# A change to a kernel

A Trainium2 kernel in raw Bass. Each change is traced through the code before it is run; then its result is given, and at the end why.

## The inputs

From the reference program:

~~~python
D_MODEL = 1024
BATCH = 1
SEQ = 512
DEPTH = 4
CHUNK = 64
N_META = 16
N_MIXERS = 3
N_POOL_LAYERS = (DEPTH + 2) // 3
N_DIFF_LAYERS = (DEPTH + 1) // 3
N_CONV_LAYERS = DEPTH // 3
POOL_WINDOWS = (2, 4, 8, 16)
POOL_GROUP = D_MODEL // len(POOL_WINDOWS)
DA_HEADS = 8
DA_HEAD_DIM = D_MODEL // (2 * DA_HEADS)
Q_BLOCK = 128
REL_BUCKETS = 32
REL_MAX_DIST = 128
CONV_WIDTH = 31
FFN_HIDDEN = ((8 * D_MODEL + 3 * 256 - 1) // (3 * 256)) * 256
RMS_EPS = 1e-6
LN_EPS = 1e-5
SUBLN_EPS = 1e-5
kernel_name = 'hybrid_pool_diffattn_conformer_trunk'
_drawn_inputs = setup_inputs
def setup_inputs(seed: int = 0) -> dict:
    key = jax.random.key(seed)
    ks = jax.random.split(key, 32)
    D, F = D_MODEL, FFN_HIDDEN
    return {
        'x': _normal(ks[0], (BATCH, SEQ, D), 1.0),
        'meta_tokens': _normal(ks[1], (N_META, D), 1.0),
        'norm_mix_g': 1.0 + _normal(ks[2], (DEPTH, D), 0.05),
        'norm_ffn_g': 1.0 + _normal(ks[3], (DEPTH, D), 0.05),
        'final_norm_g': 1.0 + _normal(ks[4], (D,), 0.05),
        'rel_bias_table': _normal(ks[5], (REL_BUCKETS, DA_HEADS), 0.5),
        'pool_w': _normal(ks[6], (N_POOL_LAYERS, len(POOL_WINDOWS), POOL_GROUP, POOL_GROUP), POOL_GROUP ** -0.5),
        'pool_b': _normal(ks[7], (N_POOL_LAYERS, D), 0.02),
        'pool_scale': 0.5 + _normal(ks[8], (N_POOL_LAYERS, D), 0.05),
        'attn_w_qkv': _normal(ks[9], (N_DIFF_LAYERS, D, 3 * D), D ** -0.5),
        'attn_w_o': _normal(ks[10], (N_DIFF_LAYERS, D, D), D ** -0.5),
        'attn_lambda_q1': _normal(ks[11], (N_DIFF_LAYERS, DA_HEAD_DIM), 0.1),
        'attn_lambda_k1': _normal(ks[12], (N_DIFF_LAYERS, DA_HEAD_DIM), 0.1),
        'attn_lambda_q2': _normal(ks[13], (N_DIFF_LAYERS, DA_HEAD_DIM), 0.1),
        'attn_lambda_k2': _normal(ks[14], (N_DIFF_LAYERS, DA_HEAD_DIM), 0.1),
        'attn_subln_g': 1.0 + _normal(ks[15], (N_DIFF_LAYERS, 2 * DA_HEAD_DIM), 0.05),
        'conv_w_in': _normal(ks[16], (N_CONV_LAYERS, D, 2 * D), D ** -0.5),
        'conv_b_in': _normal(ks[17], (N_CONV_LAYERS, 2 * D), 0.02),
        'conv_dw_w': _normal(ks[18], (N_CONV_LAYERS, CONV_WIDTH, D), CONV_WIDTH ** -0.5),
        'conv_dw_b': _normal(ks[19], (N_CONV_LAYERS, D), 0.02),
        'conv_ln_g': 1.0 + _normal(ks[20], (N_CONV_LAYERS, D), 0.05),
        'conv_ln_b': _normal(ks[21], (N_CONV_LAYERS, D), 0.02),
        'conv_w_out': _normal(ks[22], (N_CONV_LAYERS, D, D), D ** -0.5),
        'conv_b_out': _normal(ks[23], (N_CONV_LAYERS, D), 0.02),
        'ffn_w_gate': _normal(ks[24], (DEPTH, D, F), D ** -0.5),
        'ffn_w_up': _normal(ks[25], (DEPTH, D, F), D ** -0.5),
        'ffn_w_down': _normal(ks[26], (DEPTH, F, D), F ** -0.5),
    }
def setup_inputs(seed=0):
    import zlib
    import numpy as np
    out = dict(_drawn_inputs(seed))
    spreads = {}
    factors = {'conv_b_in': 6.062, 'conv_dw_b': 3.624, 'conv_ln_b': 6.416, 'conv_b_out': 4.35}
    for name, (base, spread) in spreads.items():
        noise = np.random.default_rng([zlib.crc32(name.encode()), seed]).standard_normal(out[name].shape)
        drawn = base * np.exp(spread * noise) if base else spread * noise
        out[name] = __import__('jax').numpy.asarray(drawn.astype(out[name].dtype))
    for name, factor in factors.items():
        out[name] = (out[name] * factor).astype(out[name].dtype)
    return out
~~~

## The kernel

This version passes the check below. Parts that the changes do not touch are left out, as marked.

~~~python
import itertools
import math
from contextlib import ExitStack
import numpy as np
import concourse.bass as bass
from concourse import mybir
F32 = mybir.dt.float32
F32R = mybir.dt.float32r
I32 = mybir.dt.int32
ALU = mybir.AluOpType
ACT = mybir.ActivationFunctionType
ds = bass.ds
P = 128
# ... lines 14 to 16 left out
TOK = META + SEQ
HALF = TOK // 2
NB = D // P
PAIRS = NB // 2
NF = 2816 // P
# ... lines 22 to 34 left out
EDGE = max(WINDOWS)
CUT = 2 * P
OVER = CUT - EDGE + 1
TILES = 5
LAST = 32
Z_PARTS = TILES + 1
TILE_STARTS = (0, P, OVER, OVER + P, TOK - LAST)
TILE_ROWS = (P, P, P, TOK - LAST - OVER - P, LAST)
# ... lines 43 to 48 left out
QT = SEQ // P
# ... lines 50 to 52 left out
SLOTS = 4
# ... lines 54 to 57 left out
LAST_F = 2 * LAST_PAIRS
# ... lines 59 to 77 left out
REL0 = -(TOK - 1)
REL_N = P - REL0
REL_PITCH = 656
BIAS0 = META + 3 * P
# ... lines 82 to 87 stand in the diff
(H_IN, H_POOL0, H_FFN0, H_ATTN, H_FFN1, H_CONV, H_FFN2, H_POOL3) = range(8)
(Y_POOL0, Y_FFN0, Y_ATTN, Y_FFN1, Y_CONV, Y_FFN2, Y_POOL3, Y_FFN3) = range(8)
ROOTS = (R_FFN0, R_ATTN, R_FFN1, R_FFN2, R_FFN3)
def t5_bucket(rel):
# ... lines 92 to 106 left out
def plan():
    cols, first = [], {}
    def phase(name, sizes):
        first[name] = len(cols)
        cols.extend(sizes)
        assert len(cols) % SLOTS == 0
# ... lines 113 to 138 left out
class Memory:
    def __init__(self, nc, ctx):
# ... lines 141 to 143 left out
        ctx.enter_context(nc.sbuf_tensor("arena", [P, words], F32))
# ... lines 145 to 148 left out
        self.w_raw = new("w_raw", [P, SLOTS, SLOT])
        self.w_hi = new("w_hi", [P, SLOTS, SLOT], F32R)
        self.w_lo = new("w_lo", [P, SLOTS, SLOT], F32R)
        self.ident = new("ident", [P, P])
        self.ones = new("ones", [P, P])
        self.ones_r = new("ones_r", [P, P], F32R)
        self.vec = new("vec", [P, NB * ROWS])
# ... lines 156 to 158 left out
        self.tok_x = new("tok_x", [P, 8])
# ... lines 160 to 166 left out
        self.pool_bs = new("pool_bs", [P, 2, NB])
# ... lines 168 to 178 left out
        self.vec_rows = new("vec_rows", [ROWS, D])
        self.x_rows = new("x_rows", [P, TILES, D])
# ... lines 181 to 183 left out
        self.row_squares = new("row_squares", [P, TILES, D])
# ... lines 185 to 272 left out
        self.vec_hi = new("vec_hi", [P, NB * ROWS], F32R)
        self.vec_lo = new("vec_lo", [P, NB * ROWS], F32R)
# ... lines 275 to 279 left out
        self.tap_lo = new("tap_lo", [P, 2, LAST_TAPS + 2, GROUP], F32R)
        new = Placer(nc, t_at, t_lo_at)
        self.out_rows = new("out_rows", [P, QT, D])
        self.gain_rows = new("gain_rows", [P, D])
# ... lines 284 to 289 stand in the diff
        self.rel_once_out = sem("rel_once_out")
        self.rel_out = sem("rel_out")
        self.bias_in = sem("bias_in")
        self.gain_in = sem("gain_in")
        self.out_done = sem("out_done")
        self.vec_zeroed = sem("vec_zeroed")
        self.vec_ready = sem("vec_ready")
        self.consts_ready = sem("consts_ready")
        self.rel_ready = sem("rel_ready")
        self.rows_turned = sem("rows_turned")
# ... lines 300 to 310 left out
        self.token_sums = sem("token_sums")
# ... lines 312 to 324 left out
        self.tok_cleared = sem("tok_cleared")
# ... lines 326 to 335 left out
        self.vec_bias_ready = sem("vec_bias_ready")
# ... lines 337 to 345 left out
        self.turned = sem("turned")
# ... lines 347 to 451 left out
def trunk(nc, a, out):
    cols, first = plan()
    tiles = len(cols)
    ctx = ExitStack()
    with ctx:
        m = Memory(nc, ctx)
        s = Semaphores(lambda name: ctx.enter_context(nc.semaphore(name)))
        x_in = [ctx.enter_context(nc.semaphore(f"x_in{i}")) for i in range(TILES)]
        raw_in = [ctx.enter_context(nc.semaphore(f"raw_in{i}")) for i in range(SLOTS)]
        ps = ctx.enter_context(nc.psum_tensor("ps", [P, 8, 512], F32))
# ... lines 462 to 464 left out
        def vec_col(row, block):
            return m.vec[:, ds(block * ROWS + row, 1)]
# ... lines 467 to 472 left out
        raw_flat = m.w_raw[:, :, :].rearrange("p s c -> p (s c)")
# ... lines 474 to 487 left out
        def pair_of(layer, q):
            return FFN_PAIRS * layer + q
        def raw_count(layer, q):
# ... lines 491 to 496 stand in the diff
            sp.dma_start(m.x_rows[0:META, 0, :], a["meta_tokens"]).then_inc(x_in[0], 16)
            sp.dma_start(m.x_rows[META:P, 0, :], a["x"][0, 0:P - META, :]).then_inc(x_in[0], 16)
# ... lines 499 to 506 stand in the diff
                sp.dma_start(m.vec_rows[row:row + n, :], a[name]).then_inc(s.vec_in, 16)
            sp.dma_start(m.vec_rows[ROW_CONV_IN:ROW_CONV_IN + 2, :],
                         a["conv_b_in"].rearrange("o (r n) -> (o r) n", r=2)).then_inc(s.vec_in, 16)
            for t, n in ((0, 16), (16, TAPS - 16)):
                sp.dma_start(m.vec_rows[ROW_DW + t:ROW_DW + t + n, :], a["conv_dw_w"][0, t:t + n, :]).then_inc(s.vec_in, 16)
            sp.dma_start(m.vec_rows[ROW_SUBLN:ROW_SUBLN + 1, 0:P], a["attn_subln_g"]).then_inc(s.vec_in, 16)
            def load(off, i, per, src, at_col, width):
                slot = off % SLOTS
                sp.dma_start(m.w_raw[:, slot, at_col:at_col + width].rearrange("p (k c) -> p k c", k=src.shape[1]),
                             src).then_inc(raw_in[slot], 16)
            def free(off, i, per):
                if off >= SLOTS:
                    sp.wait_ge(s.lo_ready, off + i * per - SLOTS + 1)
# ... lines 520 to 528 stand in the diff
                    for c in range(4):
                        free(t0 + c, i, 4)
                        load(t0 + c, i, 4, columns((w0, w1)[c % 2], 0, D, i * (2 * P) + (c // 2) * P), 0, SLOT)
            def load_out(name, w, split, per_round):
                t0 = first[name]
                per = per_round * len(split)
                with sp.Fori(0, NB // per_round) as i:
                    for c in range(per):
                        k0, n = sum(split[:c % len(split)]), split[c % len(split)]
                        free(t0 + c, i, per)
                        load(t0 + c, i, per, columns(w, k0 * P, n * P, i * (per_round * P) + (c // len(split)) * P),
                             0, n * P)
            def load_ffn(layer):
                wg, wu, wd = (a[name][layer] for name in ("ffn_w_gate", "ffn_w_up", "ffn_w_down"))
                part0, down0 = first[f"part{layer}"], first[f"down{layer}"]
                def load_product_pair(i, q):
                    f0 = HEAD_F + 2 * q
                    for slot, (w, f) in enumerate(((wg, f0 + 1), (wg, f0), (wu, f0 + 1), (wu, f0))):
                        if q in (0, 2 * MID_PARTS):
                            sp.wait_ge(s.lo_ready, i * 4 + (part0 + 2 * q + slot + 1))
                        else:
                            sp.wait_ge(s.op_lo, i * 12 + 3 * (2 * pair_of(layer, q) - 1 + slot // 2))
                        load(slot, 0, 4, columns(w, 0, D, i * (4 * P) + f * P), 0, SLOT)
                def load_part(i, j):
                    for c in range(4):
                        if j == 0:
                            free(part0 + c, 0, 4)
                        else:
                            sp.wait_ge(s.op_lo, i * 12 + 3 * (2 * pair_of(layer, 2 * j) - 1 + c // 2))
                        rows = wd[0:4 * P, :] if j == 0 else wd[ds(i * (4 * P) + 4 * j * P, 4 * P), :]
                        load(c, 0, 4, rows[:, c * 2 * P:(c + 1) * 2 * P].rearrange("(k p) c -> p k c", p=P), 0, SLOT)
# ... lines 560 to 567 left out
                for d in range(NB if layer < 3 else LAST_F):
                    if d < 4:
                        sp.wait_ge(s.op_lo, 3 * (2 * pair_of(layer, FFN_PAIRS) - 1 + d // 2))
# ... lines 571 to 574 left out
                    else:
                        row = (NF - LAST_F + d) * P
                        load(d, 0, 4, wd[row:row + P, :].rearrange("(o p) c -> p o c", o=1), 0, SLOT)
            load_pool("pool0", 0)
            for n, name in enumerate(("attn_lambda_q1", "attn_lambda_k1", "attn_lambda_q2", "attn_lambda_k2")):
                sp.dma_start(m.lam_rows[:, n, :], a[name].to_broadcast([P, HEAD_DIM])).then_inc(s.lam_in, 16)
            with nc.allow_non_contiguous_dma(reason="256 values, once"):
                sp.dma_start(m.table[:, :], a["rel_bias_table"].rearrange("b h -> h b")).then_inc(s.table_in, 16)
# ... lines 583 to 585 left out
            with sp.Fori(0, HEADS) as i:
                for c, (k0, n, c0) in enumerate(((0, 8, 0), (0, 8, D), (0, 4, 2 * D), (4, 4, 2 * D))):
                    free(t0 + c, i, 4)
                    load(t0 + c, i, 4, columns(w, k0 * P, n * P, i * P + c0), 0, n * P)
            t0 = first["attn_out"]
            w = a["attn_w_o"][0]
            with sp.Fori(0, 2) as i:
                for c in range(4):
                    free(t0 + c, i, 4)
                    load(t0 + c, i, 4, columns(w, 0, EARLY * P, i * (4 * P) + c * P), 0, EARLY * P)
            for c in range(LATE_TILES):
                free(t0 + NB + c, 0, 0)
                load(t0 + NB + c, 0, 0, w[EARLY * P:D, c * 2 * P:(c + 1) * 2 * P].rearrange("(k p) c -> p k c", p=P), 0, 512)
# ... lines 599 to 605 left out
            sp.wait_ge(s.products, 2 * PRODUCTS * pair_of(3, FFN_PAIRS))
            sp.dma_start(m.gain_rows[:, :], a["final_norm_g"].rearrange("(o n) -> o n", o=1).to_broadcast([P, D]))\
                .then_inc(s.gain_in, 16)
            for i in range(QT):
                for ready, c in ((s.first_ready, 0), (s.second_ready, SEQ)):
                    sp.wait_ge(ready, i + 1)
                    sp.dma_start(out[0, i * P:(i + 1) * P, c:c + SEQ], m.out_rows[:, i, c:c + SEQ]).then_inc(s.out_done, 16)
# ... lines 613 to 619 stand in the diff
            pool.memset(m.ident[:, :], 0.0)
            pool.memset(m.ones[:, :], 1.0)
            pool.drain()
            pool.affine_select(out=m.ident[:, :], in_=m.ident[:, :], compare_op=ALU.not_equal, fill=1.0, base=0,
# ... lines 624 to 626 left out
            for g, win in enumerate(WINDOWS):
# ... lines 628 to 630 left out
            for g, win in enumerate(WINDOWS):
# ... lines 632 to 639 left out
            for at in (BAND0, FIRST0):
                for g, win in enumerate(WINDOWS):
# ... lines 642 to 645 left out
            diagonal = m.ident[:, :].rearrange("p (o c) -> p o c", o=1).to_broadcast([P, 4, P])
# ... lines 647 to 650 left out
            def sum_squares(r, hn):
                wait(pool, s.token_sums, r)
# ... lines 653 to 747 left out
            def add_raw(c):
                for n in range(2):
                    slot = (first["conv_in"] + 2 + n) % SLOTS if c % 2 == 0 else (first["conv_in"] + n) % SLOTS
                    pool.wait_ge(s.negated, 2 * c + n - 1)
                    pool.dma_start(m.w_lo[:, slot, :], m.w_raw[:, slot, :], accum_op=ALU.add).then_inc(s.lo_added[n], 16)
# ... lines 753 to 784 left out
        def _(pe):
# ... lines 786 to 794 left out
            def sum_tokens(r, starts=(0, 128, 256, 384, TOK - P), bank=7):
                pe.wait_ge(s.sumsq_ready, NB * (pool_sums(r) + 1))
                for n, t in enumerate(starts):
# ... lines 798 to 802 left out
                mm.then_inc(s.token_sums, 1)
            def sum_squares(square, hf):
# ... lines 805 to 808 left out
                mm.then_inc((s.ln_sums, s.token_sums)[hf], 1)
            def sum_channels(r):
# ... lines 811 to 814 left out
                mm.then_inc(s.token_sums, 1)
# ... lines 816 to 819 left out
                                   start=True, stop=True)
                mm.then_inc(s.rstd_sums, 1)
            def pool_layer(name, which, r, yn, hn):
                t0 = first[name]
# ... lines 824 to 830 stand in the diff
                    for g in groups:
                        if i == 0:
                            pe.wait_ge(s.lo_ready, t0 + g + 1)
                            pe.wait_ge(s.y_ready, NB * yn + 2 * g + 2)
                        out = ps[0:rows, base + g // 2, (g % 2) * 256:(g % 2 + 1) * 256]
                        for k in range(2):
                            at = (2 * g + k) * TOK + TILE_STARTS[i]
                            for n, (y, w) in enumerate(((m.y_hi, m.w_hi), (m.y_lo, m.w_hi), (m.y_hi, m.w_lo))):
                                mm = pe.matmul(out, y[:, at:at + rows], w[:, (t0 + g) % SLOTS, k * 256:(k + 1) * 256],
                                               start=k == 0 and n == 0, stop=k == 1 and n == 2)
                        if i == TILES - 1:
                            mm.then_inc(s.tile_used, 1)
                    if i < TILES - 1 and g == 3:
                        mm.then_inc(s.z_done, 1)
                if r in SUMS_OF_ROWS:
# ... lines 846 to 849 left out
                    for i in range(3, TILES):
                        rows_times_weights(i)
                    pe.wait_ge(s.band_ready, 1)
                else:
# ... lines 854 to 857 left out
                    sum_tokens(r, TILE_STARTS)
                    for i in range(2, TILES):
                        rows_times_weights(i)
                    pe.wait_ge(s.bands_in, 16)
            def windows(d, which, hn, tiles=range(TILES)):
                g, base = d // 2, 4 + 2 * (d % 2)
                low, high = ps[:, base, CUT:512], ps[:, base + 1, 0:WIDE]
                def z_of(i):
                    if d == 0 and i == 0:
                        pe.wait_ge(s.z_ready, Z_PARTS * which + TILES - 1)
                    if d in (0, NB // 2) and i == TILES - 1:
                        pe.wait_ge(s.z_ready, Z_PARTS * which + TILES + d // (NB // 2))
# ... lines 870 to 905 left out
            def pair_layer(name, n, e0, r, yn, hn, t0, half, conv=False, pooled=None):
                tile0 = first[name]
                def head_by_blocks():
# ... lines 909 to 919 left out
                    if pooled is None:
                        pe.wait_ge(s.lo_ready, tile0 + 2)
                    for k in range(NB):
                        pe.wait_ge(s.y_ready, NB * yn + k + 1)
                        for c in range(2):
                            if r == R_FFN1 and k == 0 and c == 1:
                                pe.wait_ge(s.h_ready, NB * hn + 7)
                            if pooled is not None and k == 0:
                                pe.wait_ge(s.lo_ready, tile0 + c + 1)
# ... lines 929 to 977 left out
            def out_layer(name, hn, x_hi, x_lo, split, per_round, ready, ready0, entry, t0=0, half=HALF):
                tile0 = first[name]
# ... lines 980 to 1001 left out
            def conv_out():
                tile0 = first["conv_out"]
# ... lines 1004 to 1010 left out
                for g in range(4):
                    pe.wait_ge(s.lo_ready, tile0 + g + 1)
# ... lines 1013 to 1021 left out
                for g in range(4, NB):
                    pe.wait_ge(s.lo_ready, tile0 + g + 1)
# ... lines 1024 to 1173 left out
            def project(h, par, c, k0, k1):
                head = isinstance(h, int) and h == 0
                tile0 = first["attn"]
# ... lines 1177 to 1210 left out
            def score_meta(h):
                cols = group_cols(h)
# ... lines 1213 to 1233 left out
            def weights_times_v(h):
                v_strips = m.v_hi[0:STACK, 0, :]
                pe.matmul(ps[:, 4, 0:QT * P], v_strips, m.wtm[:, :, :].rearrange("p j e -> p (j e)"), start=True, stop=False)
                for i in range(QT):
                    row, cols_i = (i, slice(i * P, QT * P)) if i < QT - 1 else (1, slice(0, P))
# ... lines 1239 to 1241 left out
                if group_of(h):
                    cols = group_cols(h)
# ... lines 1244 to 1246 left out
            def o_sums(h):
# ... lines 1248 to 1253 left out
                mm.then_inc(s.turned, 1)
            def spread_factors(h):
# ... lines 1256 to 1264 left out
                if group_of(h):
                    cols = group_cols(h)
# ... lines 1267 to 1269 left out
                mm.then_inc(s.turned, 1)
            def turn_v(h):
# ... lines 1272 to 1277 left out
                mm.then_inc(s.turned, 1)
# ... lines 1279 to 1325 left out
            def turn_last_weights(h):
# ... lines 1327 to 1331 left out
                mm.then_inc(s.turned, 1)
            def attention_step(h, par, proj, mid, old):
# ... lines 1334 to 1365 left out
                if mid:
                    banks67_free(h, "w01")
                    turn_weights(h1, (0, 1)).then_inc(s.turned, 1)
# ... lines 1369 to 1377 left out
                if mid:
                    banks67_free(h, "w2")
                    turn_weights(h1, (2,)).then_inc(s.turned, 1)
            def attention_last_scores():
# ... lines 1382 to 1399 left out
                turn_weights(h1, (0, 1)).then_inc(s.turned, 1)
# ... lines 1401 to 1408 left out
                turn_weights(h1, (2,)).then_inc(s.turned, 1)
# ... lines 1410 to 1425 left out
            def unread(n):
                for _ in range(n):
                    pe.matmul(ps[:, 6, 0:P], m.ones[:, :], m.ones[:, :], start=True, stop=True)
            pe.wait_ge(s.consts_ready, 1)
            unread(6)
            for i, n in enumerate(TILE_ROWS):
                pe.wait_ge(x_in[i], 32 if i == 0 else 16)
                if i >= 3:
                    pe.wait_ge(s.turned_read, i - 2)
                for d in range(NB):
# ... lines 1436 to 1449 stand in the diff
            attention_step(1, 1, True, True, False)
            with pe.Fori(1, HEADS // 2 - 1) as i:
                for par in range(2):
                    attention_step(i * 2 + par, par, True, True, True)
# ... lines 1454 to 1488 left out
        def _(act):
            def split_hi(t, i, per, n):
                if n == 0:
                    return
                slot = t % SLOTS
                act.wait_ge(raw_in[slot], (i * (per // SLOTS) + (t // SLOTS + 1 + pairs_done(first, t))) * 16)
                if t >= SLOTS:
                    act.wait_ge(s.tile_used, i * per + (t - SLOTS + 1))
                act.activation(m.w_hi[:, slot, 0:n], m.w_raw[:, slot, 0:n], ACT.Copy).then_inc(s.hi_ready, 1)
            def y_hi(d, hn, yn, row, t0, n):
                act.wait_ge(s.h_ready, d + (NB * hn + 1))
                act.activation(blk(m.y_hi, d, t0, n), blk(m.h, d, t0, n), ACT.Copy, scale=vec_col(row, d))\
                   .then_inc(s.y_hi_ready, 1)
            def root(r, eps):
                act.wait_ge(s.token_sums, r + 1)
                act.activation(halves(m.square[:, :]), banks(6, HALF), ACT.Abs_reciprocal_sqrt, scale=1.0 / D, bias=eps)\
                   .then_inc(s.rooted, 1)
            def squares(ready, ready0, src, square):
                for d in range(NB):
                    act.wait_ge(ready, ready0 + d + 1)
                    act.activation(blk(square, d), blk(src, d), ACT.Square).then_inc(s.square_ready, 1)
            def negative_hi(t):
                act.activation(m.w_lo[:, t % SLOTS, :], m.w_raw[:, t % SLOTS, :], ACT.Copy, scale=-1.0)\
                   .then_inc(s.negated, 1)
            def rounds(name, groups, per_group, n_rounds, epilogue, peel=False, early=0, given=None, negate=False):
                tiles_of = ahead(name, groups, per_group, n_rounds)
                per_round = groups // n_rounds
                def one(i, last, ahead=0, head=False):
                    for g in range(per_round):
                        for t, n in given[g] if last and given and g in given else tiles_of(last, g):
                            if not (last and g < early):
                                split_hi(t + ahead, i, per_round * per_group, n)
# ... lines 1521 to 1526 left out
                    with act.Fori(int(peel), n_rounds - 1) as i:
                        one(i, False)
                one(n_rounds - 1, True)
# ... lines 1530 to 1540 stand in the diff
                    act.wait_ge(s.token_sums, r + 1)
                act.wait_ge(s.vec_bias_ready, 1)
                def add_bias(d):
                    act.wait_ge(s.y_ready, NB * y_in + d + 1)
                    act.activation(blk(m.h, d), blk(m.h, d), ACT.Identity, bias=m.pool_bs[:, which, d:d + 1])\
# ... lines 1546 to 1550 left out
                for i in range(TILES):
                    base, n = 2 * (i % 4), TILE_ROWS[i]
                    if i == TILES - 1:
                        for b in range(2):
                            act.wait_ge(s.tile_used, tile0 + 2 * b + 2)
                            act.activation(m.z_hi[0:n, i, b * 512:(b + 1) * 512], ps[0:n, base + b, :], ACT.Copy,
                                           scale=m.tok_r[0:n, i:i + 1]).then_inc(s.z_hi_ready, 1)
                            split_hi(tile0 + 4 + b, 0, 0, cols[tile0 + 4 + b])
                        break
                    act.wait_ge(s.z_done, (TILES - 1) * which + i + 1)
# ... lines 1561 to 1566 left out
                for d in range(NB):
                    y_hi(d, hn, yn, row, 0, TOK)
                    act.activation(blk(m.x_square, d), blk(m.h, d), ACT.Square).then_inc(s.square_ready, 1)
# ... lines 1570 to 1574 left out
            def ffn(layer, hn, yn, row, t0=0, n=TOK):
# ... lines 1576 to 1590 left out
                def operands_hi(i, q, kind, step, j=None):
                    mat = matrix_of(layer, q, kind)
                    hi = ring[kind][0]
                    if step == 1:
                        for slot in ((0, 1) if kind == "gate" else (2, 3)):
                            act.wait_ge(raw_in[slot], i * 48 + raw_count(layer, q))
# ... lines 1597 to 1614 left out
                def tile_hi(i, j, c):
                    act.wait_ge(raw_in[c], i * 48 + (part0 // 4 + j + 1 + pair_of(layer, 2 * j)) * 16)
                    act.wait_ge(s.products, i * 28 + (14 * pair_of(layer, 2 * j) - 7))
                    act.activation(m.w_hi[:, c, :], m.w_raw[:, c, :], ACT.Copy).then_inc(s.hi_ready, 1)
# ... lines 1619 to 1670 left out
                if layer == 3:
                    act.wait_ge(s.products, 2 * PRODUCTS * pair_of(layer, FFN_PAIRS))
                    for c in range(SLOTS, LAST_F):
                        t = down0 + c
                        act.wait_ge(raw_in[t % SLOTS], (t // SLOTS + 1 + pairs_done(first, t)) * 16)
# ... lines 1676 to 1679 left out
                def next_y(d):
                    y_hi(d, hn, yn, row, 0, TOK)
                    if layer == 2:
                        act.activation(blk(m.x_square, d), blk(m.h, d), ACT.Square).then_inc(s.square_ready, 1)
# ... lines 1684 to 1700 left out
            def weights_hi(h, what, j0, j1, group=None):
                act.wait_ge(s.turned, turn_number(h, what) + 1)
# ... lines 1703 to 1715 left out
            def copy_rows(h):
# ... lines 1717 to 1729 left out
                act.activation(m.o_sq[:, META:], m.o_raw[:, META:], ACT.Square).then_inc(s.o_squares, 1)
# ... lines 1731 to 1753 left out
            def attention_step(h, proj, mid, old):
# ... lines 1755 to 1786 left out
                if mid:
                    act.wait_ge(s.turned, turn_number(h, "v") + 1)
# ... lines 1789 to 1800 left out
                if proj:
                    split_hi(t0 + 4, h, 4, SLOT)
                elif mid:
                    split_hi(first["attn_out"] + 4, 0, 0, EARLY * P)
# ... lines 1805 to 1808 left out
                if proj:
                    split_hi(t0 + 5, h, 4, SLOT)
                elif mid:
                    split_hi(first["attn_out"] + 5, 0, 0, EARLY * P)
# ... lines 1813 to 1820 left out
                if proj:
                    if not (isinstance(h, int) and h == 0):
                        act.wait_ge(s.scores_done, tile_number(h1, QT - 1) + 1)
                    for c, x in enumerate((m.q, m.k)):
                        act.wait_ge(s.qkv_read, h * 3 + (c + 1))
                        act.activation(m.qk_hi[:, c, :], x[:, :], ACT.Copy).then_inc(s.qk_hi_ready, 1)
                if old and not mid:
                    split_hi(first["attn_out"] + NB, 0, 0, 512)
                    rest_of_diagonal()
                    om_hi(h2)
                    o_hi(h2)
# ... lines 1832 to 1844 stand in the diff
            act.wait_ge(s.bands_out, 16)
            act.wait_ge(s.rel_once_out, 16)
            act.dma_start(rel_dram, rel_once.rearrange("h (o n) -> h o n", o=1).to_broadcast([HEADS, P, REL_PITCH]))\
                .then_inc(s.rel_out, 16)
            ffn(0, H_FFN0, Y_ATTN, ROW_MIX + 1)
            act.wait_ge(s.tile_used, first["attn"])
            for t in (m.wtm[:, :, :], m.v_hi[0:STACK, 0:1, :], m.qkm_hi, m.qkm_lo, m.v_meta[:, 0:P].rearrange("p (o c) -> p o c", o=1)):
                n = t.shape[0]
                zero = m.ident[0:n, :].rearrange("p (o c) -> p o c", o=1).to_broadcast(list(t.shape))
# ... lines 1854 to 1865 left out
            for d in range(NB):
                y_hi(d, H_ATTN, Y_FFN1, ROW_FFN + 1, 0, TOK)
                act.activation(blk(m.o_square, d), blk(m.h, d), ACT.Square).then_inc(s.square_ready, 1)
                if d in (1, 3):
                    split_hi(first["up1"] + d // 2, 0, 0, SLOT)
            ffn(1, H_FFN1, Y_CONV, ROW_MIX + 2)
            def clear_edges():
                for t in (m.tap_hi, m.tap_lo):
                    for at in (LAST_TAPS + 1, LAST_TAPS - TENSOR_TAPS, 0):
                        act.activation(t[:, :, at, :], m.ident[:, :].rearrange("p (b c) -> p b c", b=2), ACT.Copy, scale=0.0)
# ... lines 1876 to 1922 left out
            act.activation(m.vec_hi[:, :], m.vec[:, :], ACT.Copy).then_inc(s.vec_hi_ready, 1)
# ... lines 1924 to 1951 left out
            def conv_out(d):
                y_hi(d, H_CONV, Y_FFN2, ROW_FFN + 2, 0, TOK)
                act.activation(blk(m.cv_square, d), blk(m.h, d), ACT.Square).then_inc(s.square_ready, 1)
# ... lines 1955 to 1958 left out
            for i in range(QT):
                for b in range(2):
                    act.wait_ge(s.rows_done, 2 * i + b + 1)
                    act.activation(m.out_squares[:, b * SEQ:(b + 1) * SEQ], ps[:, 2 * i + b, :], ACT.Square,
                                   accum_out=m.row_parts[:, 2 * i + b:2 * i + b + 1]).then_inc(s.row_summed, 1)
                act.wait_ge(s.first_mean, i + 1)
                act.wait_ge(s.row_summed, 2 * i + 2)
                act.activation(m.tok_t[:, i:i + 1], m.row_parts[:, 2 * i + 1:2 * i + 2], ACT.Sqrt, scale=1.0 / D,
                               bias=m.tok_x[:, i:i + 1]).then_inc(s.row_rooted, 1)
# ... lines 1968 to 1972 left out
        def _(dve):
            def split_lo(t, i, per, n):
                if n == 0:
                    return
                slot = t % SLOTS
                dve.wait_ge(s.hi_ready, i * per + (t + 1))
                dve.tensor_tensor(m.w_lo[:, slot, 0:n], m.w_raw[:, slot, 0:n],
                                  m.w_hi[:, slot, 0:n].bitcast(F32), ALU.subtract).then_inc(s.lo_ready, 1)
# ... lines 1981 to 2015 left out
            def rstd_of_diagonal(r):
                dve.wait_ge(s.token_sums, r + 1)
# ... lines 2018 to 2028 left out
            def row_factors_of(r):
                dve.wait_ge(s.token_sums, r + 1)
# ... lines 2031 to 2035 left out
            def rounds(name, groups, per_group, n_rounds, epilogue, before=None, early=0, first_part=None, given=None,
# ... lines 2037 to 2039 left out
                def one(i, last, head=False):
                    for g in range(per_round):
                        if first_part and early:
                            first_part(i * per_round + g)
                        for t, n in given[g] if last and given and g in given else tiles_of(last, g):
                            if split and not (last and g < early):
                                split_lo(t + (early if head else 0), i, per_round * per_group, n)
# ... lines 2047 to 2059 left out
            def pool_layer(name, which, r, yn, hn, row):
                tile0 = first[name]
                def last_rows(which, b):
                    i, n = TILES - 1, TILE_ROWS[TILES - 1]
# ... lines 2064 to 2067 left out
                def add_windows(d):
                    base = 4 + 2 * (d % 2)
                    dve.wait_ge(s.h_biased, NB * which + d + 1)
                    dve.wait_ge(s.pooled, NB * which + d + 1)
                    means = ps[:, base:base + 2, :].rearrange("p b n -> p (b n)")[:, CUT:CUT + TOK]
# ... lines 2073 to 2084 stand in the diff
                       .then_inc(s.band_ready, 1)
                row_factors_of(r)
                if name == "pool0":
                    dve.wait_ge(s.lam_in, 16 * 4)
                    for n in range(2):
                        dve.drain()
                        e = dve.tensor_tensor_reduce(out=m.lam_prod[:, :], in0=m.lam_rows[:, 2 * n, :],
                                                     in1=m.lam_rows[:, 2 * n + 1, :], scale=1.0, scalar=0.0, op0=ALU.mult,
                                                     op1=ALU.add, accum_out=m.lam_s[:, n:n + 1])
                    e.then_inc(s.lam_sums, 1)
                    dve.tensor_scalar(m.sub_gain[:, :], vec_col(ROW_SUBLN, 0), 1.0 - LAM_INIT, None, ALU.mult)
                for i in range(TILES):
                    base, n = 2 * (i % 4), TILE_ROWS[i]
                    dve.wait_ge(s.z_hi_ready, Z_PARTS * which + i + 1)
                    if i == TILES - 1:
# ... lines 2100 to 2105 left out
                split_lo(tile0 + 4, 0, 0, cols[tile0 + 4])
# ... lines 2107 to 2109 left out
                y_lo(0, yn, row, 0, TOK)
                split_lo(tile0 + 5, 0, 0, cols[tile0 + 5])
# ... lines 2112 to 2137 left out
            def ffn(layer, r, yn, row, t0=0, half=HALF):
# ... lines 2139 to 2185 left out
                def first_sum(i, q, kind):
                    for slot in ((0, 1) if kind == "gate" else (2, 3)):
                        dve.wait_ge(raw_in[slot], i * 48 + raw_count(layer, q))
# ... lines 2189 to 2341 left out
            def meta_maxima(h):
                rows = group_cols(h)
                n = rows.stop - rows.start
                for c in range(2):
                    dve.tensor_tensor_reduce(out=m.meta_scores[rows, c, 0:n], in0=ps[rows, 4 + c, META_AT:META_AT + n],
                                             in1=m.bias_meta[rows, rows], scale=1.0, scalar=LOWEST, op0=ALU.add, op1=ALU.max,
                                             accum_out=m.meta_max[rows, c:c + 1])
# ... lines 2349 to 2391 left out
            def guess_factors(h, step):
                dve.wait_ge(s.turned, turn_number(step, "sums") + 1)
# ... lines 2394 to 2406 left out
            def norm_rows(h, step):
                dve.wait_ge(s.turned, turn_number(step, "o") + 1)
# ... lines 2409 to 2449 left out
            def attention_step(h, par, mid, old):
# ... lines 2451 to 2481 left out
                if mid:
                    dve.wait_ge(s.turned, turn_number(h, "w01") + 1)
# ... lines 2484 to 2499 left out
            def attention_last_scores():
# ... lines 2501 to 2517 left out
                split_lo(out0 + 3, 0, 0, EARLY * P)
                dve.wait_ge(s.turned, turn_number(h, "w01") + 1)
# ... lines 2520 to 2524 left out
                split_lo(out0 + 4, 0, 0, EARLY * P)
# ... lines 2526 to 2528 left out
                split_lo(out0 + 5, 0, 0, EARLY * P)
            def attention_end():
# ... lines 2531 to 2534 left out
                for c in (6, 7):
                    split_lo(out0 + c, 0, 0, EARLY * P)
# ... lines 2537 to 2539 left out
                split_lo(out0 + NB, 0, 0, 512)
                norm_rows(h2, h)
                om_lo(h2)
                o_lo(h2)
                add_early(6)
                split_lo(out0 + NB + 1, 0, 0, 512)
# ... lines 2546 to 2567 stand in the diff
                                     in1=m.lam_s[:, 2:3], op0=ALU.add, op1=ALU.subtract)
            ffn(0, R_FFN0, Y_ATTN, ROW_MIX + 1)
            attention_step(0, 0, False, False)
            attention_step(1, 1, True, False)
# ... lines 2572 to 2580 left out
            for d in range(NB):
                add_late(d)
                if d in (1, 4):
                    y_lo(d // 3, Y_FFN1, ROW_FFN + 1, 0, TOK)
                if d in (3, 5):
                    split_lo(first["up1"] + d // 5, 0, 0, SLOT)
            for d in range(2, NB):
                y_lo(d, Y_FFN1, ROW_FFN + 1, 0, TOK)
            ffn(1, R_FFN1, Y_CONV, ROW_MIX + 2)
            conv_parity = [0]
            dve.wait_ge(s.vec_hi_ready, 1)
            dve.tensor_tensor(m.diag[:, :], m.ident[:, 0:GROUP], m.ident[:, GROUP:P], ALU.add)
            dve.tensor_tensor(m.vec_lo[:, :], m.vec[:, :], m.vec_hi[:, :].bitcast(F32), ALU.subtract)\
# ... lines 2594 to 2689 left out
            def second_root(step):
                x, r, t = (v[:, HALF:TOK] for v in (m.square, m.rstd, m.cv_mean))
                if step == 0:
                    dve.wait_ge(s.token_sums, R_LN + 1)
# ... lines 2694 to 2772 left out
~~~

## The check

Each version is built for the chip and then run in the instruction-level simulator with its race detector on. The run must end, and the outputs must be finite and agree with the reference within bounds. A version can fail by a data race, a semaphore race, a deadlock, NaN or inf, wrong values, a read of memory that it has not written, or a refusal by the build. The simulator fills memory that was never written with NaN and refuses most reads of bytes that still belong to an earlier tile. The race detector takes semaphore waits and drains, with what follows from them, as order. Queue order serves between TensorE's matmuls and transposes, except in the row-tile case below; on another engine it does not order a compute instruction's write after an earlier compute instruction's read, whatever the distance. It also counts as data races, when nothing orders them, two engines on one PSUM bank and 32-partition quadrant, reads included; two matmuls from different row tiles of one tiling mode into one bank and quadrant; and two Pool instructions in which different Q7 cores both read or both write the same 16 partitions, the cores being counted from each operand's start partition. A wait on an engine's compute instruction covers its earlier compute instructions. Most reads of SBUF or PSUM bytes last written under another tensor's name are refused, padding included.

## Change 1, to the kernel above

~~~diff
--- before.py
+++ after.py
@@ -82,6 +82,7 @@
 (ROW_MIX, ROW_FFN, ROW_POOL_B, ROW_POOL_S, ROW_CONV_IN, ROW_DW, ROW_DWB, ROW_LNG, ROW_LNB,
  ROW_CONV_OUT, ROW_SUBLN) = 0, 4, 8, 10, 12, 14, 45, 46, 47, 48, 49
 ROWS = 50
+MIX_ROWS = 4
 (R_POOL0, R_FFN0, R_ATTN, R_FFN1, R_CONV, R_LN, R_FFN2, R_POOL3, R_FFN3) = range(9)
 SUMS_OF_ROWS = (R_POOL0,)
 SUMS_OF_SQUARES = (R_FFN0, R_FFN1, R_FFN2, R_POOL3, R_FFN3)
@@ -284,6 +285,9 @@
         self.out_squares = new("out_squares", [P, D])
 class Semaphores:
     def __init__(self, sem):
+        self.mix_in = sem("mix_in")
+        self.mix_ready = sem("mix_ready")
+        self.half_turned = sem("half_turned")
         self.vec_in = sem("vec_in")
         self.lam_in = sem("lam_in")
         self.table_in = sem("table_in")
@@ -491,6 +495,11 @@
             return 16 * (first[f"part{layer}"] // 4 + 1 + min(q // 2, MID_PARTS) + pair_of(layer, q) + 1)
         def matrix_of(layer, q, kind):
             return 2 * pair_of(layer, q) + (kind == "up")
+        def turned_blocks(i, b):
+            seen = CUT - OVER if i == 2 else 0
+            at, n = TILE_STARTS[i] + seen, TILE_ROWS[i]
+            return (m.h[:, 4 * b * TOK:4 * (b + 1) * TOK].rearrange("p (d t) -> p d t", d=4)[:, :, at:at + n - seen],
+                    ps[:, 2 * (i % 3) + b, :].rearrange("p (d t) -> p d t", d=4)[:, :, seen:n])
         block = ctx.enter_context(nc.Block())
         @block.sync
         def _(sp):
@@ -499,8 +508,11 @@
             for i in range(1, TILES):
                 t, n = TILE_STARTS[i] - META, LAST if i == TILES - 1 else P
                 sp.dma_start(m.x_rows[0:n, i, :], a["x"][0, t:t + n, :]).then_inc(x_in[i], 16)
+            sp.dma_start(m.vec_rows[ROW_MIX:ROW_MIX + MIX_ROWS, :], a["norm_mix_g"]).then_inc(s.mix_in, 16)
+            pool_tile = lambda j, g: a["pool_w"][j, g].rearrange("(k p) c -> p k c", p=P)
+            sp.dma_start(m.w_raw[:, 0, 0:512].rearrange("p (k c) -> p k c", k=2), pool_tile(0, 0)).then_inc(raw_in[0], 16)
             sp.wait_ge(s.vec_zeroed, 1)
-            for row, name in ((ROW_MIX, "norm_mix_g"), (ROW_FFN, "norm_ffn_g"), (ROW_POOL_B, "pool_b"),
+            for row, name in ((ROW_FFN, "norm_ffn_g"), (ROW_POOL_B, "pool_b"),
                               (ROW_POOL_S, "pool_scale"), (ROW_DWB, "conv_dw_b"), (ROW_LNG, "conv_ln_g"),
                               (ROW_LNB, "conv_ln_b"), (ROW_CONV_OUT, "conv_b_out")):
                 n = a[name].shape[0]
@@ -520,9 +532,9 @@
             def columns(w, rows0, n_rows, c):
                 return w[rows0:rows0 + n_rows, ds(c, P)].rearrange("(k p) c -> p k c", p=P)
             def load_pool(name, j):
-                for g in range(4):
+                for g in range(j == 0, 4):
                     free(first[name] + g, 0, 0)
-                    load(first[name] + g, 0, 0, a["pool_w"][j, g].rearrange("(k p) c -> p k c", p=P), 0, 512)
+                    load(first[name] + g, 0, 0, pool_tile(j, g), 0, 512)
             def load_pairs(name, w0, w1, n):
                 t0 = first[name]
                 with sp.Fori(0, n // 2) as i:
@@ -613,7 +625,8 @@
             sp.wait_ge(s.out_done, 16 * 2 * QT)
         @block.gpsimd
         def _(pool):
-            pool.memset(m.vec_rows[:, :], 0.0).then_inc(s.vec_zeroed, 1)
+            pool.memset(m.vec_rows[32:ROWS, :], 0.0).then_inc(s.vec_zeroed, 1)
+            pool.drain()
             pool.memset(m.tok_x[:, :], 1.0).then_inc(s.tok_cleared, 1)
             pool.memset(m.rms_eps, RMS_EPS)
             pool.memset(m.ln_eps, LN_EPS)
@@ -824,7 +837,9 @@
                 def rows_times_weights(i, groups=range(4)):
                     base = 2 * (i % 4)
                     rows = TILE_ROWS[i]
-                    if i == 3 and r not in SUMS_OF_ROWS:
+                    if i == 3 and r in SUMS_OF_ROWS:
+                        pe.wait_ge(s.vec_ready, 1)
+                    elif i == 3:
                         pe.wait_ge(s.rstd_ready, r + 1)
                     if i == 4:
                         pe.wait_ge(s.z_ready, Z_PARTS * which + 1)
@@ -1436,14 +1451,19 @@
                     mm = pe.transpose(ps[:, 2 * (i % 3) + d // 4, (d % 4) * P:(d % 4) * P + n],
                                       m.x_rows[0:n, i, d * P:(d + 1) * P], m.ident[0:n, 0:n])
                 mm.then_inc(s.rows_turned, 1)
-            unread(6)
-            pe.wait_ge(s.vec_in, 16 * 12)
+            pe.wait_ge(s.mix_in, 16)
+            for d in range(NB):
+                mm = pe.transpose(ps[:, 6, d * MIX_ROWS:(d + 1) * MIX_ROWS], m.vec_rows[0:MIX_ROWS, d * P:(d + 1) * P],
+                                  m.ident[0:MIX_ROWS, 0:MIX_ROWS])
+            mm.then_inc(s.rows_turned, 1)
+            pe.wait_ge(s.mix_ready, 1)
+            unread(3)
+            pe.wait_ge(s.vec_in, 16 * 11)
             for d in range(NB):
                 mm = pe.transpose(ps[:, 7, d * ROWS:(d + 1) * ROWS], m.vec_rows[:, d * P:(d + 1) * P],
                                   m.ident[0:ROWS, 0:ROWS])
             mm.then_inc(s.rows_turned, 1)
-            unread(15)
-            pe.wait_ge(s.vec_ready, 1)
+            unread(2)
             pool_layer("pool0", 0, R_POOL0, Y_POOL0, H_POOL0)
             ffn(0, R_FFN0, Y_FFN0, H_POOL0, pooled=0)
             attention_step(0, 0, True, False, False)
@@ -1530,11 +1550,15 @@
             def pool_layer(name, which, r, y_in, hn, yn, row):
                 tile0 = first[name]
                 if name == "pool0":
-                    act.wait_ge(s.vec_ready, 1)
+                    act.wait_ge(s.mix_ready, 1)
                     for d in range(NB):
                         y_hi(d, H_IN, Y_POOL0, ROW_MIX + 0, 0, TOK)
-                        if d in (1, 3):
-                            split_hi(tile0 + (3 + d) // 2, 0, 0, cols[tile0 + (3 + d) // 2])
+                        if d % 2 == 0:
+                            split_hi(tile0 + d // 2, 0, 0, cols[tile0 + d // 2])
+                        if d == 3:
+                            row_squares(3)
+                        if d == 5:
+                            row_squares(4).then_inc(s.token_sums, 1)
                     act.wait_ge(s.band_built, 1)
                     act.activation(m.bands[:, :, 0:LOW0], m.bands_raw[:, :, :], ACT.Copy).then_inc(s.band_hi_ready, 1)
                 else:
@@ -1832,13 +1856,19 @@
                     for c in range(1, LATE_TILES):
                         split_hi(first["attn_out"] + NB + c, 0, 0, 512)
             act.wait_ge(s.tok_cleared, 1)
-            for i, n in enumerate(TILE_ROWS):
+            def row_squares(i):
+                n = TILE_ROWS[i]
                 act.wait_ge(x_in[i], 32 if i == 0 else 16)
-                e = act.activation(m.row_squares[0:n, i, :], m.x_rows[0:n, i, :], ACT.Square,
-                                   accum_out=m.tok_x[0:n, i:i + 1])
-            e.then_inc(s.token_sums, 1)
-            for t in range(2):
-                split_hi(t, 0, 0, cols[t])
+                return act.activation(m.row_squares[0:n, i, :], m.x_rows[0:n, i, :], ACT.Square,
+                                      accum_out=m.tok_x[0:n, i:i + 1])
+            def turned_half(i):
+                act.wait_ge(s.rows_turned, i + 1)
+                x, turned = turned_blocks(i, 1)
+                act.activation(x, turned, ACT.Copy).then_inc(s.half_turned, 1)
+            for i in range(3):
+                row_squares(i)
+                if i > 0:
+                    turned_half(i + 1)
             pool_layer("pool0", 0, R_POOL0, Y_POOL0, H_POOL0, Y_FFN0, ROW_FFN + 0)
             act.wait_ge(s.lam_sums, 1)
             act.activation(m.lam_s[:, 2:4], m.lam_s[:, 0:2], ACT.Exp).then_inc(s.lam_exps, 1)
@@ -2073,12 +2103,11 @@
                     dve.scalar_tensor_tensor(out=blk(m.h, d), in0=means, scalar=vec_col(ROW_POOL_S + which, d),
                                              in1=blk(m.h, d), op0=ALU.mult, op1=ALU.add).then_inc(s.h_ready, 1)
                 if name == "pool0":
-                    for c in (0, 1):
-                        split_lo(tile0 + c, 0, 0, cols[tile0 + c])
                     for d in range(NB):
                         y_lo(d, Y_POOL0, ROW_MIX + 0, 0, TOK)
-                        if d in (1, 3):
-                            split_lo(tile0 + (3 + d) // 2, 0, 0, cols[tile0 + (3 + d) // 2])
+                        if d % 2 == 0:
+                            split_lo(tile0 + d // 2, 0, 0, cols[tile0 + d // 2])
+                    all_vectors()
                     dve.wait_ge(s.band_hi_ready, 1)
                     dve.tensor_tensor(m.bands[:, :, LOW0:BANDS], m.bands_raw[:, :, FIRST0:FIRST0 + EDGE],
                                       m.bands[:, :, FIRST0:FIRST0 + EDGE].bitcast(F32), ALU.subtract)\
@@ -2546,22 +2575,28 @@
                 add_early(7)
                 for c in range(2, LATE_TILES):
                     split_lo(out0 + NB + c, 0, 0, 512)
-            for i, n in enumerate(TILE_ROWS):
+            by_block = m.vec[:, :].rearrange("p (d r) -> p r d", d=NB)
+            def all_vectors():
+                dve.wait_ge(s.rows_turned, TILES + 2)
+                turned = ps[:, 7, 0:NB * ROWS].rearrange("p (d r) -> p r d", d=NB)
+                dve.tensor_copy(by_block[:, MIX_ROWS:ROWS, :], turned[:, MIX_ROWS:ROWS, :]).then_inc(s.vec_ready, 1)
+                dve.wait_ge(s.vec_ready, 1)
+                dve.tensor_tensor(m.pool_bs[:, :, :], by_block[:, ROW_POOL_B:ROW_POOL_B + 2, :],
+                                  by_block[:, ROW_POOL_S:ROW_POOL_S + 2, :], ALU.mult).then_inc(s.vec_bias_ready, 1)
+            for i in range(TILES):
                 dve.wait_ge(s.rows_turned, i + 1)
-                seen = CUT - OVER if i == 2 else 0
-                at = TILE_STARTS[i] + seen
-                for b in range(2):
-                    e = dve.tensor_copy(m.h[:, 4 * b * TOK:4 * (b + 1) * TOK].rearrange("p (d t) -> p d t", d=4)[:, :, at:at + n - seen],
-                                        ps[:, 2 * (i % 3) + b, :].rearrange("p (d t) -> p d t", d=4)[:, :, seen:n])
-                if i < TILES - 1:
+                for b in range(1 if i in (2, 3) else 2):
+                    x, turned = turned_blocks(i, b)
+                    if i == TILES - 1 and b == 1:
+                        dve.wait_ge(s.half_turned, 2)
+                    e = dve.tensor_copy(x, turned)
+                if i < 2:
                     e.then_inc(s.turned_read, 1)
             e.then_inc(s.h_ready, NB)
             dve.wait_ge(s.rows_turned, TILES + 1)
-            dve.tensor_copy(m.vec[:, :], ps[:, 7, 0:NB * ROWS]).then_inc(s.vec_ready, 1)
-            dve.drain()
-            by_block = m.vec[:, :].rearrange("p (d r) -> p r d", d=NB)
-            dve.tensor_tensor(m.pool_bs[:, :, :], by_block[:, ROW_POOL_B:ROW_POOL_B + 2, :],
-                              by_block[:, ROW_POOL_S:ROW_POOL_S + 2, :], ALU.mult).then_inc(s.vec_bias_ready, 1)
+            dve.tensor_copy(by_block[:, 0:MIX_ROWS, :], ps[:, 6, 0:NB * MIX_ROWS].rearrange("p (d r) -> p r d", d=NB))\
+               .then_inc(s.mix_ready, 1)
+            dve.wait_ge(s.mix_ready, 1)
             pool_layer("pool0", 0, R_POOL0, Y_FFN0, H_POOL0, ROW_FFN + 0)
             dve.wait_ge(s.lam_exps, 1)
             dve.scalar_tensor_tensor(out=m.neg_lam[:, :], in0=m.lam_s[:, 3:4], scalar=-LAM_INIT,
~~~

### Trace

1. The hunks in diff order.
- `MIX_ROWS = 4`.
- Three semaphores are added: `mix_in`, `mix_ready`, `half_turned`.
- `turned_blocks(i, b)` returns a slice of `m.h` and one of PSUM bank `2*(i%3)+b`.
- SP loads `vec_rows[0:4]` on `mix_in` and pool tile 0 into `w_raw` slot 0 on `raw_in[0]`, both before the `vec_zeroed` wait. `norm_mix_g` leaves the later list.
- `load_pool` starts at g=1 for j=0.
- Pool clears only `vec_rows[32:50]`, then drains.
- PE: `rows_times_weights(3)` of pool0 waits for `vec_ready`. A transpose of the mix rows into bank 6 is added, `vec_in` is now waited to 16*11, and the `unread` counts change.
- ACT: it waits for `mix_ready`, the splits move to d=0,2,4,6, squares of tiles 3 and 4 move to d=3 and d=5, and two half tiles are copied out of PSUM.
- DVE: splits move, `all_vectors()` is added, the turning loop is shortened and a mix copy is added.

2. Are all bytes of `vec_rows` written before the full transpose? Rows 0..3 come by `mix_in`, 4..7 FFN, 8..9 and 10..11 pool, 12..13 conv_in, 14..29 and 30..44 taps, 45..48 the four single rows. Row 49 has only columns 0:128 loaded, and the memset of 32:50 supplies the rest. No row below 32 depends on the memset. SP's loads into 32..49 follow `sp.wait_ge(s.vec_zeroed, 1)`, and the early load touches only 0..3.

3. DMA count: the list has seven names, plus one conv_in, two tap loads and one subln, which is 11. `pe.wait_ge(s.vec_in, 16 * 11)` is therefore the full count. The mix load has its own semaphore waited to 16, as the Trainium skill's DMA page asks: only a full 16 means landed.

4. Q7 cores: memset `[32:50]` counts cores from its start partition, so core 0 writes 32..47, while the `tok_x` memset has core 2 there. Is that a conflict between Pool writes? The new `pool.drain()` stands between them.

5. Tile 0: `pool_tile(0, 0)` is [128, 2, 256], and the destination is `w_raw[:, 0, 0:512]` with k=2, so shapes agree. `raw_in[0]` gets 16 once, because `range(True, 4)` skips g=0. For the later layer `range(False, 4)` loads all four. The first tile needs no free wait, since `off >= SLOTS` is false for 0.

6. PSUM turning. PE at i=3 waits `turned_read` 1 and at i=4 waits 2. DVE now increments at i=0 and i=1, both halves being its own there, so banks 0/1 and 2/3 are free when rewritten. Tile 2 sits in banks 4/5: DVE reads 4, ACT reads 5. Tile 3 sits in banks 0/1: DVE reads 0, ACT reads 1. Tile 4 in 2/3 is DVE's. Within a tile, DVE and ACT do not read the same bank.

7. ACT runs squares 0, 1, then `turned_half(2)` (wait `rows_turned` 3), squares 2, then `turned_half(3)` (wait 4). PE reaches 4 after DVE has read tile 0, so no cycle forms. Shapes: tile 2 has seen=15, columns 15:128, 113 into h at 256..369. Tile 3 has 127 columns into 369..496, tile 4 has 32 into 496..528. The h writes are disjoint.

8. Does `h_ready` cover ACT's h writes? DVE waits `half_turned` 2 before the last copy (i=4, b=1), and that copy carries `then_inc(s.h_ready, NB)`. DVE's own `y_lo` reads also come after that wait.

9. Mix path. Eight transposes fill bank 6 columns 0..31, four per block. The increment takes `rows_turned` to 6, which DVE waits as `TILES + 1`. The copy views the source as p r d and writes `vec[d*50 + r]`, exactly what `vec_col(row, d)` reads. PE waits `mix_ready` before `unread(3)` rewrites bank 6, and that wait also covers both engines' reads of banks 0..5. The pool layer may then write those banks. DVE itself waits `mix_ready` before reading the scalars; such a same-engine read is stale without a wait, per the Trainium skill's VectorE page.

10. Full vectors. The second transpose set takes `rows_turned` to 7, and `all_vectors` waits `TILES + 2`. PE gets there needing only `mix_ready` and DMAs. Products with i=0,1,2 use banks 0..5. At i=3 (banks 6/7) PE waits `vec_ready`, so DVE's read of bank 7 is over. Is there a deadlock? DVE reaches `all_vectors` after eight `y_lo` and four splits, which need ACT and loads only. ACT needs `mix_ready`, `h_ready`, `raw_in` and `x_in`. No cycle.

11. Does writing `vec` rows 4..49 meet ACT's reads of row 0? The bytes differ, and DVE has by then consumed the y_hi results of all eight blocks. `pool_bs` is computed after `dve.wait_ge(s.vec_ready, 1)`, replacing the drain. ACT's readers of `pool_bs` and of ROW_FFN follow its `vec_bias_ready` wait. DVE's `sub_gain` follows `all_vectors`.

12. Split order: ACT splits tiles 0..3 at d=0,2,4,6 and DVE follows the same order. `hi_ready` and `lo_ready` remain t+1, and the next tile is still `tile0 + 4`.

13. `token_sums`: only `row_squares(4)` increments, after all five tiles on ACT. DVE's `row_factors_of(R_POOL0)` waits 1 and comes later. `tok_cleared` is still waited first. The PE increments belong to later layers.

14. Closures: `row_squares`, `all_vectors` and `by_block` are bound before the pool0 call in their functions, and the second pool layer does not take that branch.

15. Lifetimes: squares of tiles 3 and 4 and PE's read of `vec_rows` now overlap the writing of y and of the split weights. Whether `x_rows`, `row_squares` or `vec_rows` share arena bytes with those is set in left-out placement lines. Nothing printed shows an overlap. Writers of z come after PE's `z_done`, later in PE's order than the transposes.

16. Weighing: no printed line fails. The riskiest new access is ACT's read of bank 1 and write of `m.h` for tile 3. It is closed by `dve.wait_ge(s.half_turned, 2)` ahead of the `h_ready` and `mix_ready` increments. The remaining doubt is the unseen placement in step 15. The forecast is that the version passes.

Verdict before the run: it passes the check (chance of passing: 83 in 100).

### Result

The version passed the check. It also gave the right result on a Trainium2 chip.

## Why change 1 passed

A near version failed with a data race:

~~~text
RaceCondition: Serialization hazard (Pool instruction with Q7 core 0 writing SBUF partitions 32-47 then Pool instruction with Q7 core 2 writing SBUF partitions 32-47): the earlier instruction is Pool instruction #5 and engine Pool is only synchronized with Pool instructions through #4 when the current instruction issues; two Q7 cores both reading, or both writing, the same 16 SBUF partitions at the same time can corrupt data and hang the Pool engine (seen on trn2 hardware). Make the Pool engine wait for the earlier instruction's completion before it issues the current one.
Earlier instruction:
[cut]
~~~

From that version to this one:

~~~diff
--- before.py
+++ after.py
@@ -627,4 +627,5 @@
         def _(pool):
             pool.memset(m.vec_rows[32:ROWS, :], 0.0).then_inc(s.vec_zeroed, 1)
+            pool.drain()
             pool.memset(m.tok_x[:, :], 1.0).then_inc(s.tok_cleared, 1)
             pool.memset(m.rms_eps, RMS_EPS)
~~~

The easiest place to break is the narrowed clear on Pool. The old `pool.memset(m.vec_rows[:, :], 0.0)` started at partition 0, as does `pool.memset(m.tok_x[:, :], 1.0)`, so each Q7 core kept the same partitions in both.

The new operand is `m.vec_rows[32:ROWS, :]`, with ROWS = 50. Counted from its start partition, core 0 writes 32 to 47 and core 1 writes 48 and 49. In the `tok_x` memset, which starts at 0, core 2 writes 32 to 47. The buffers differ, but two cores then write the same 16 partitions. Issue order on Pool does not hold the second core back.

The near version lacks only `pool.drain()` between these two memsets. Its message names exactly this: Pool instruction #5 with core 0 writing 32-47, then one with core 2 writing 32-47, with Pool synchronized only through #4. That these are the two memsets is read from the code. The drain supplies the missing order.

The deciding rule comes from the message and from the check's rule for Pool. The Trainium skill's GPSIMD page adds that consecutive Pool instructions are no barrier between cores.

The other risk, the halves of `m.h` that ACT copies, is held by `dve.wait_ge(s.half_turned, 2)` before the last copy raises `h_ready`. No run shows the version without that wait.

The trace in hindsight. The forecast was right. Step 4 decided the near version's fault: it asked about core 0 against core 2 on partitions 32 to 47 and closed it with `pool.drain()`. Steps 6 to 8 close the new ACT copies, and steps 9 to 11 the split of the vectors.

Recounted: 7 + 1 + 2 + 1 = 11 loads; 113, 127 and 32 columns; `rows_turned` 6 and then 7. 

Step 15 rested on left-out placement lines. The pass settles that doubt for the simulator's run, and the version also gave the right result on the chip. Step 16 ranked the bank 1 copy as the riskiest access, while the near version failed at the place of step 4.

To carry over. When a Pool memset is narrowed to a slice that starts at another partition, recount which Q7 core covers each 16 partitions in it and in the Pool instructions beside it, even where the buffers differ, and look for a drain or wait between them.
